# A change to a kernel

A Trainium2 kernel in raw Bass. Each change is traced through the code before it is run; then its result is given, and at the end why.

## The inputs

From the reference program:

~~~python
D_MODEL = 1024
BATCH = 1
SEQ = 512
DEPTH = 2
CTX_LEN = 256
GRID_W = 64
N_EVEN = (DEPTH + 1) // 2
N_ODD = DEPTH // 2
EPS = 1e-6
D_FOURIER = D_MODEL // 2
N_FOURIER_GROUPS = 4
FOURIER_GROUP_DIM = D_FOURIER // N_FOURIER_GROUPS
D_HYENA = D_MODEL // 2
HYENA_EMB_DIM = 33
HYENA_BANDS = (HYENA_EMB_DIM - 1) // 2
HYENA_FILTER_WIDTH = 64
HYENA_TARGET = 1e-2
HYENA_FAST_DECAY_PCT = 0.3
HYENA_SLOW_DECAY_PCT = 1.5
HYENA_MIN_DECAY = math.log(HYENA_TARGET) / HYENA_FAST_DECAY_PCT
HYENA_MAX_DECAY = math.log(HYENA_TARGET) / HYENA_SLOW_DECAY_PCT
MLA_HEADS = 16
Q_LORA_RANK = 256
KV_LORA_RANK = 128
QK_NOPE_DIM = 64
QK_ROPE_DIM = 32
V_HEAD_DIM = 64
QK_HEAD_DIM = QK_NOPE_DIM + QK_ROPE_DIM
ROPE_THETA = 10000.0
Q_BLOCK = 128
D_FF = 2816
N_MEM = 256
DA_HEADS = 4
DA_HEAD_DIM = 64
DA_V_DIM = 2 * DA_HEAD_DIM
DA_WIDTH = DA_HEADS * DA_V_DIM
HG_HEADS = 4
HG_DK = 128
HG_DV = 128
HG_WIDTH = HG_HEADS * HG_DV
HG_CHUNK = 64
HG_MIN_FORGET = 1e-20
MX_HEADS = 4
CONV_W = 3
def setup_inputs(seed=0):
    out = dict(first_inputs(seed))
    for name, value in second_inputs(seed + 1).items():
        if name != "x":
            out[name + "_2"] = value
    return out
def setup_inputs(seed=0):
    import zlib
    import numpy as np
    out = dict(_drawn_inputs(seed))
    spreads = {}
    factors = {'ctx': 3.252,
     'norm1': 7.996,
     'norm2': 33.733,
     'b_mod': 3.244,
     'ffn_conv_b': 64.0,
     'hy_conv_b': 8.0,
     'hy_filt_b1': 8.0,
     'hy_filt_b2': 8.0,
     'hy_filt_b3': 8.0,
     'hy_freq': 8.0,
     'mla_q_a_norm': 63.108,
     'mla_kv_a_norm': 64.0,
     'mla_q_norm': 58.258,
     'mla_k_norm': 64.0,
     'da_lambda_2': 3.129,
     'da_norm_g_2': 33.149,
     'hg_lb_fwd_2': 8.0,
     'hg_lb_bwd_2': 8.0,
     'hg_norm_g_2': 29.293,
     'conv_b_2': 6.651,
     'mem_2': 4.727,
     'w_mem_kv_2': 4.661}
    for name, (base, spread) in spreads.items():
        noise = np.random.default_rng([zlib.crc32(name.encode()), seed]).standard_normal(out[name].shape)
        drawn = base * np.exp(spread * noise) if base else spread * noise
        out[name] = __import__('jax').numpy.asarray(drawn.astype(out[name].dtype))
    for name, factor in factors.items():
        out[name] = (out[name] * factor).astype(out[name].dtype)
    return out
~~~

## The kernel

This version passes the check below. Parts that the changes do not touch are left out, as marked.

~~~python
import math
from contextlib import ExitStack
from functools import partial
from itertools import chain, count
import numpy as np
import concourse.bass as bass
from concourse import mybir
ALU = mybir.AluOpType
ACT = mybir.ActivationFunctionType
AX = mybir.AxisListType.X
F32 = mybir.dt.float32
F32R = mybir.dt.float32r
# ... lines 13 to 15 left out
S = 512
SC = 256
DFF = 2816
FT = DFF // 128
EPS = 1e-6
# ... lines 21 to 31 stand in the diff
               ("ffn_conv_b", 44), ("hy_conv_w", 36), ("hy_conv_b", 12), ("hy_bias", 4),
               ("mla_q_a_norm", 2), ("mla_kv_a_norm", 1), ("ln_in_g_2", 8), ("ln_in_b_2", 8),
               ("hg_lb_fwd_2", 8), ("hg_lb_bwd_2", 8), ("ln1_g_2", 16), ("ln1_b_2", 16),
               ("conv_w_2", 264), ("conv_b_2", 88), ("ln2_g_2", 16), ("ln2_b_2", 16),
               ("filt", 4)]:
    PCOLS[_n] = _at
    _at += _w
NP = _at
ROWS = {"mla_q_norm": 0, "mla_k_norm": 96, "da_norm_g_2": 192, "hg_norm_g_2": 448, "da_lambda_2": 704}
NROW = 1216
class Steps:
# ... lines 43 to 45 left out
    def up(self, *key):
        self.n += 1
        if key:
            assert Steps.counted or key not in self.value, key
            self.value[key] = self.n
        return self.sem, 1
    def at(self, *key):
        if not Steps.counted:
            return self.sem, self.value.get(key, 0)
        return self.sem, self.value[key]
    def now(self):
        return self.sem, self.n
# ... lines 58 to 68 left out
class Banks:
# ... lines 70 to 73 left out
        self.turn, self.holder, self.kept = list(range(8)), [None] * 8, set()
        self.place, self.former, self.pools = {}, {}, {}
    def claim(self, pool, n):
        self.pools[pool] = [x for x in self.turn if x not in self.kept][:n]
        self.kept.update(self.pools[pool])
    def take_in(self, pool, *key):
        b = self.pools[pool].pop(0)
        self.pools[pool].append(b)
        self.former[key], self.holder[b], self.place[key] = self.holder[b], key, b
        return b
    def release(self, pool):
        for b in self.pools.pop(pool):
            self.kept.discard(b)
            self.turn.remove(b)
            self.turn.append(b)
    def take(self, *key):
        b = next(x for x in self.turn if x not in self.kept)
        self.turn.remove(b)
        self.turn.append(b)
        self.former[key], self.holder[b] = self.holder[b], key
        self.place[key] = b
        return b
# ... lines 96 to 103 left out
    def emptied(self, key, steps, *name):
        up = steps.up(*name)
        self.empty[key] = (steps.sem, steps.n)
        return up
    def free(self, *key):
        before = self.former[key]
        if before is None:
            return None, 0
        return self.empty[before] if Steps.counted else (None, 0)
# ... lines 113 to 117 left out
class Engine:
    def __init__(self, e):
        self.e, self.met = e, {}
    def wait_ge(self, sem, value):
        if value > self.met.get(id(sem), 0):
            self.met[id(sem)] = value
            self.e.wait_ge(sem, value)
# ... lines 125 to 139 left out
        self.copy, self.activation, self.mul = e.copy, e.activation, e.mul
# ... lines 141 to 143 left out
        self.tensor_tensor, self.tensor_copy, self.memset = e.tensor_tensor, e.tensor_copy, e.memset
class Ring:
# ... lines 146 to 151 stand in the diff
    def raw(self, src, n, parts=128):
        if self.n == len(self.order):
            self.order.append((src, parts, n))
        self.n += 1
        return self.n - 1
# ... lines 157 to 163 stand in the diff
        self.ask(self.p + SPLITS)
        return self.p - 1
    def here(self, name):
        at = self.beside.setdefault(self.n, [])
        if name not in at:
            at.append(name)
    def ap(self, r):
        src, parts, n = self.order[r]
        return self.tile[0:parts, r % SLOTS, 0:n]
    def landed(self, r):
        return self.sems[r % SLOTS], 16 * (r // SLOTS + 1)
    def frees(self, r, steps, *name):
        up = steps.up(*name)
        self.freed[r] = (steps.sem, steps.n)
        return up
    def frees_too(self, r, steps):
        self.freed[r] = (steps.sem, steps.n)
class Parts:
    def __init__(self, high, low):
        self.high, self.low = high, low
# ... lines 184 to 187 left out
        self.key, self.units = key, units
        self.last, self.kt = units[-1][0], units[-1][2]
class Linear:
    def __init__(self, ring, name):
        self.ring, self.name, self.groups = ring, name, []
    def group(self, key, srcs):
        units = []
        for src, n, k0, k1 in srcs:
# ... lines 196 to 199 left out
    def rows(self, src, n0, n1, kt, per=8, k0=0, kind="n"):
        for n in range(n0, n1):
            self.group((kind, n) if kind != "n" else n,
                       [(src[n][:, (k0 + a) * 128:(k0 + min(a + per, kt)) * 128], (min(a + per, kt) - a) * 128,
                         a, min(a + per, kt)) for a in range(0, kt, per)])
        return self
    def crossed(self, src, n, kt, per):
        units = [[] for _ in range(n)]
# ... lines 208 to 214 left out
    for _ in gen:
        pass
def program(nc, dr, out):
    ctx = ExitStack()
    with ctx:
# ... lines 220 to 223 left out
        X = sb("X", [128, 8, S])
        CX = sb("CX", [128, 8, SC])
        ringt = sb("ring", [128, SLOTS, SLOT])
        pv = sb("pv", [128, NP])
        rows = sb("rows", [128, NROW])
# ... lines 229 to 236 left out
        T = sb("T", [128, NT, 512])
        WH = sb("WH", [128, SPLITS, SLOT], F32R)
        WL = sb("WL", [128, SPLITS, SLOT], F32R)
        base = (nc.sbuf_base + 31) // 32 * 32
        slab = sb("slab", [128, ARENA + 8])
        AR = nc.alloc_sbuf_tensor_at("AR", [128, ARENA], F32, offset=base)
# ... lines 243 to 258 stand in the diff
        def ps(*key):
            return PS[bank.place[key]]
        def col(name, i, parts=128):
            return pv[0:parts, PCOLS[name] + i:PCOLS[name] + i + 1]
# ... lines 263 to 273 left out
        def hx(k):
# ... lines 275 to 280 left out
            return [(dr[name][lead][c][q], 1024, 2 * q, 2 * q + 2) for q in range(4)]
        def ffn_plan(name, wname, dname, i, nst):
# ... lines 283 to 289 stand in the diff
                if p + 1 < len(sizes):
# ... lines 291 to 296 stand in the diff
        L_out = Linear(ring, "fh_out").rows(dr["fh_w_out"], 0, 8, 8)
        L_ffn0 = ffn_plan("ffn0", "ffn_w_up", "ffn_w_down", 0, 2)
        L_a = Linear(ring, "mla_a").rows(dr["mla_w_a"], 0, 3, 8)
        L_o = Linear(ring, "mla_o").rows(dr["mla_w_o"], 0, 8, 8)
        L_ffn1 = ffn_plan("ffn1", "ffn_w_up", "ffn_w_down", 1, 1)
        L_tok, L_mq, L_hg, L_hv, L_mix, L_ffb = [], [], [], [], [], []
        for l_ in range(2):
# ... lines 304 to 308 left out
            L_hg.append(Linear(ring, f"hg{l_}").rows(dr["w_in_feat"][l_], 0, 12, 8))
            t_ = Linear(ring, f"hv{l_}")
            for c_ in (3, 4):
# ... lines 312 to 336 stand in the diff
                ring.rest += 1
# ... lines 338 to 347 stand in the diff
            opened = []
            for g in pair:
                streams = ins(g)
# ... lines 351 to 353 left out
            for k in range(pair[0].kt):
                c = slice(k * 128, k * 128 + 128)
                for g, streams, bs, p in opened:
                    if k == 0:
                        pe.wait_ge(*low_done(p))
                    for i, (get, N, ready) in enumerate(streams):
# ... lines 360 to 362 left out
                        pe.wait_ge(*ready.high(k))
                        pe.matmul(o, WH[:, p % SPLITS, c], get(k)[0], k == 0, False)
                        pe.matmul(o, WL[:, p % SPLITS, c], get(k)[0], False, False)
                for g, streams, bs, p in opened:
                    for i, (get, N, ready) in enumerate(streams):
                        pe.wait_ge(*ready.low(k))
                        m = pe.matmul(PS[bs[i]][:, 0:N], WH[:, p % SPLITS, c], get(k)[1], False, k == g.kt - 1)
                    if k == g.kt - 1:
                        m.then_inc(*split.pe.up("used", p))
                yield
        def unit_pe(pe, L, g, unit, streams, bs, order=None):
            p, k0, k1 = unit
# ... lines 375 to 377 left out
            for k in order:
                c = slice((k - k0) * 128, (k - k0) * 128 + 128)
                high, low = WH[:, p % SPLITS, c], WL[:, p % SPLITS, c]
                first, last = k0 == 0 and k == order[0], k1 == g.kt and k == order[-1]
                for i, (get, N, ready) in enumerate(streams):
                    o = PS[bs[i]][:, 0:N]
                    xh, xl = get(k)
# ... lines 385 to 411 left out
        def linear_pe(pe, L, ins, beside=None, groups=None, front=0):
# ... lines 413 to 520 left out
        COLUMNS = {"in": [(c, j) for c in (4, 5, 6) for j in range(4)],
# ... lines 522 to 633 left out
                pool.tensor_copy(T[:, acc, 0:N], src).then_inc(*nm.g.up("add", name, k))
            else:
                pool.wait_ge(*nm.g.at("add", name, k - 1))
                pool.tensor_tensor(T[:, acc, 0:N], T[:, acc, 0:N], src, ALU.add).then_inc(*nm.g.up("add", name, k))
# ... lines 638 to 642 left out
        def whole_pe(pe, name, N, at, shared=None):
# ... lines 644 to 653 left out
            dve.tensor_scalar(T[:, r, 0:N], ps("sum", name)[:, 0:N], 1.0 / DD, eps, ALU.mult,
                              ALU.add).then_inc(*bank.emptied(("sum", name), nm.v, "ms", name))
# ... lines 656 to 681 left out
            def low(j):
                k, s = items[j]
                if in_pool(sts, k, s, inplace):
                    return
                hi, lo = sts[s].parts(k)
                dve.wait_ge(*nm.a.at("high", name, j))
                dve.scalar_tensor_tensor(lo, part_d(sts, j, k, s, inplace), sts[s].bias(k), hi, ALU.add,
                                         ALU.subtract).then_inc(*nm.v.up("low", name, j))
# ... lines 690 to 698 left out
                root = ps("whole", q.name)[:, 0:q.N] if q.r is None else T[:, q.r, 0:q.N]
# ... lines 700 to 750 left out
        def ln_sums_a(act, q, n, done):
            if n == 0:
                act.activation(spare[:, :], ones[:, 0:1], ACT.Sqrt).then_inc(*nm.a.up())
            act.wait_ge(*done)
            if n >= 2:
                act.wait_ge(*nm.g.at("add", q.name + "2", n - 2))
            act.activation(T[:, 4 + n % 2, :], X[:, n, :], ACT.Square).then_inc(*nm.a.up("square", q.name, n))
        def ln_sums_g(pool, q, n, done):
            if n < 7:
                gather_g(pool, q.name, n, 6, X[:, n, :], S, done)
                gather_g(pool, q.name + "2", n, 7, T[:, 4 + n % 2, :], S, nm.a.at("square", q.name, n))
# ... lines 762 to 786 left out
            dve.scalar_tensor_tensor(t, ps("sum", q.name)[:, 0:128], 1.0 / D, T[:, 2, 0:128], ALU.mult,
                                     ALU.subtract).then_inc(*bank.emptied(("sum", q.name), nm.v))
# ... lines 789 to 794 left out
        def mean_a(act, q):
            act.wait_ge(*nm.pe.at("first total", q.name))
            act.activation(T[:, 2, 0:128], ps("first", q.name)[:, 0:128], ACT.Square, scale=1.0 / D).then_inc(
                *bank.emptied(("first", q.name), nm.a, "square of mean", q.name))
            root_a(act, q.name, 128, 0)
            act.wait_ge(*nm.pe.at("mean", q.name))
            act.mul(T[:, 1, :], ps("mean", q.name)[:, :], 1.0 / D).then_inc(*nm.a.up("mean", q.name))
        def ln_g(pool, q):
            for k in range(OFF, 8):
                pool.wait_ge(*nm.a.at("mean", q.name))
                pool.tensor_tensor(X[:, k, :], X[:, k, :], T[:, 1, :], ALU.subtract).then_inc(*nm.g.up("off", q.name, k))
# ... lines 806 to 841 left out
        def conv_a(act, steps, name, dst, src, w1, b):
            act.activation(dst, src, ACT.Identity, scale=w1, bias=b).then_inc(*steps.up("conv", *name))
# ... lines 844 to 953 left out
        ORDER = ((0, 0), (0, 1), (1, 0))
# ... lines 955 to 1106 left out
            dve.reciprocal(sm[:, 192:200], ps("sizes")[:, 0:8]).then_inc(*bank.emptied(("sizes",), hy.v, "rn"))
# ... lines 1108 to 1342 left out
        def out_v(dve):
            for k in range(4, 8):
                for s in range(2):
                    hi, lo = halves[s](k)
                    dve.wait_ge(*trn.a.at("y", k, s))
                    dve.tensor_tensor(lo, y_of(k, s), hi, ALU.subtract).then_inc(*trn.v.up("low", k, s))
            for g in L_out.groups:
                residual_v(dve, L_out, g, g.key, 2, 0, 2)
        def out_g(pool):
            for s in (1, 0):
                for k in range(4):
                    hi, lo = halves[s](k)
                    pool.wait_ge(*trn.a.at("y", k, s))
                    pool.tensor_tensor(lo, y_of(k, s), hi, ALU.subtract).then_inc(*trn.g.up("low", k, s))
            for g in L_out.groups:
                rest_to(pool, g.last + 2)
                residual_g(pool, g.key, ["n1x", "n1c"])
            rest_to(pool, g.last + 3)
# ... lines 1361 to 1367 stand in the diff
        def gate_tile(L, n, s, val_conv):
            N = (S, SC)[s]
            return T[:, (2 * n + s) % 4 if L.nst == 2 else n % 2 if val_conv else n % 4, 0:N]
        def ffn_pe(pe, L, ready, beside=None):
            def ins(g):
                if g.key[0] == "up":
                    return [(halves[s], (S, SC)[s], ready(s)) for s in range(L.nst)]
                o = L.bounds[g.key[0]]
                return [(lambda k, s=s: hidden(L, o + k, s), (S, SC)[s],
                         lambda k, s=s: [fw.v.at("low", L.name, o + k, s)]) for s in range(L.nst)]
            linear_pe(pe, L, ins, beside, front=2)
        def ffn_a(act, L, cw, cb, val_conv, down_a, end=lambda: None, beside=iter(())):
            slots = 8 if L.nst == 2 else 12
            for x, g in enumerate(L.groups):
# ... lines 1382 to 1384 left out
                kind, nn = g.key
# ... lines 1386 to 1388 left out
                n, val = nn // 2, nn % 2
# ... lines 1390 to 1413 left out
        def ffn_v(dve, L, cw, val_conv, down_v, beside=iter(())):
# ... lines 1415 to 1433 left out
                        dve.tensor_tensor(d, d, d2, ALU.mult).then_inc(*fw.v.up("gated", L.name, n, s))
# ... lines 1435 to 1445 left out
        def ffn_g(pool, L, down_g, end=lambda: None):
# ... lines 1447 to 1452 left out
        def is_final(L, g):
            return g.key[0] == len(L.sizes) - 1
        def ffn1_v(dve, L, beside=iter(())):
            def down(dve, L, g):
                residual_v(dve, L, g, g.key[1], 5, L.i, L.nst)
            ffn_v(dve, L, lambda j, n: col("ffn_conv_w", 66 * L.i + 22 * j + n), False, down, beside)
        def ffn1_a(act, L, sums, beside=iter(())):
            def down(act, L, g):
                if is_final(L, g):
                    residual_a(act, L, g, g.key[1], sums)
# ... lines 1463 to 1465 left out
            def down(pool, L, g):
                if is_final(L, g):
                    residual_g(pool, g.key[1], sums)
            ffn_g(pool, L, down)
        def last_ffn_a(act, L, q, cw, cb, val_conv, beside=iter(())):
            def down(act, L, g):
                if is_final(L, g):
                    ln_sums_a(act, q, g.key[1], lin.v.at("res", L.name, g.key, 0))
            ffn_a(act, L, cw, cb, val_conv, down, lambda: mean_a(act, q), beside)
        def last_ffn_g(pool, L, q):
            def down(pool, L, g):
                if is_final(L, g):
                    ln_sums_g(pool, q, g.key[1], lin.v.at("res", L.name, g.key, 0))
            ffn_g(pool, L, down, lambda: ln_g(pool, q))
# ... lines 1480 to 1502 left out
            def ready(s):
                return parts_done("n2", sts, s)
# ... lines 1505 to 1902 left out
        def latent(heads, last_mod, front, turn, back, values, high, banks=lambda: None, end=lambda i: None):
# ... lines 1904 to 1984 left out
            def high(k):
                if k:
                    lat_low_v(dve, k - 1)
# ... lines 1988 to 1992 left out
            def high(k):
                if k < 6:
                    lat_high_a(act, k)
# ... lines 1996 to 2114 left out
        def ln_a(act, q, between=lambda: None, casts=0):
# ... lines 2116 to 2375 left out
        TOTS = {1: 4096, 2: 8192, 4: 4096, 8: 5632, 16: 6400, 32: 26624, 64: 26816, 128: 26912}
# ... lines 2377 to 2729 left out
        def mix_pe(pe, l):
            L, streams = L_mix[l], [(mixed, S, lambda k: [trn.v.at("mix", l, k)])]
# ... lines 2732 to 2755 left out
        def mix_g(pool, l, q):
            rest_to(pool, L_mix[l].groups[0].units[0][0] + 2)
            for g in L_mix[l].groups:
                rest_to(pool, g.last + 2)
# ... lines 2760 to 2772 stand in the diff
        ins_of = [ln_in, ln_2[0]]
        def tensor(pe):
            pe.wait_ge(*lds["ident"])
            pe.wait_ge(*st0.g.at("ones"))
# ... lines 2777 to 2801 left out
            for l in range(2):
                ready = parts_done(ins_of[l].name, [ins_of[l]], 0, True)
# ... lines 2804 to 2820 left out
                ln_pe(pe, ln_1[l], lin.v.at("res", L_mix[l].name, 7, 0))
                if l == 0:
                    mem_keys_pe(pe, 1, lambda: whole_pe(pe, ln_1[0].name, S, 0))
# ... lines 2824 to 2836 stand in the diff
            dve.wait_ge(*lds["masks"])
            dve.tensor_copy(masks[:, :], buf(20480, 640).bitcast(I32)).then_inc(*st0.v.up("masks"))
# ... lines 2839 to 2941 left out
        def gpsimd(pool):
            pool.memset(cs[:, :, :], 0.0).then_inc(*st0.g.up("zero"))
            pool.memset(ones[:, :], 1.0).then_inc(*st0.g.up("ones"))
# ... lines 2945 to 2958 left out
            for l in range(2):
# ... lines 2960 to 2962 left out
                rest_to(pool, g.last + 3)
                recur_in_g(pool, l)
# ... lines 2965 to 2971 stand in the diff
            sp.dma_start(X[:, :, :], dr["xT"]).then_inc(*lds["x"])
            sp.dma_start(CX[:, :, :], dr["ctxT"]).then_inc(*lds["cx"])
            sp.dma_start(buf(20480, 640).bitcast(I32), dr["masks"]).then_inc(*lds["masks"])
            for r in range(len(ring.order) + 1):
                for name in ring.beside.get(r, ()):
                    if name == "inputs":
                        sp.dma_start(rows[:, :], dr["rows"]).then_inc(*lds["rows"])
# ... lines 2979 to 2981 left out
                        sp.dma_start(wf[0:64, :], dr["filt_w"]).then_inc(*lds["fw"])
                        sp.dma_start(tabs, dr["rope1f"].rearrange("p (a b) -> p a b", a=4)).then_inc(*lds["rope"])
                    elif name == "cond in":
                        sp.wait_ge(*nm.a.at("high", "n0", 15))
                        sp.wait_ge(*nm.v.at("low", "n0", 14))
                        sp.wait_ge(*nm.g.at("low", "n0", 15))
# ... lines 2988 to 3047 left out
    for L in (S, SC):
# ... lines 3049 to 3062 left out
    for s_, L in enumerate((S, SC)):
# ... lines 3064 to 3111 left out
    arr["rows"] = _np.tile(_np.concatenate([a[n].reshape(-1) for n in ROWS])[None, :], (128, 1))
# ... lines 3113 to 3120 left out
    fw = _np.zeros((64, 192), _np.float32)
# ... lines 3122 to 3146 left out
    arr["w_down"] = tiled(a["w_down_2"])
    nc = _bacc.Bacc("TRN2", target_bir_lowering=False, num_devices=1, dynamic_dma_scratch_size=1024)
    arrays, dr = {}, {}
# ... lines 3150 to 3152 left out
        dr[name] = nc.dram_tensor(f"in_{name}", v.shape, _mybir.dt.from_np(v.dtype), kind="ExternalInput").ap()
# ... lines 3154 to 3158 left out
~~~

## The check

Each version is built for the chip and then run in the instruction-level simulator with its race detector on. The run must end, and the outputs must be finite and agree with the reference within bounds. A version can fail by a data race, a semaphore race, a deadlock, NaN or inf, wrong values, a read of memory that it has not written, or a refusal by the build. The simulator fills memory that was never written with NaN and refuses most reads of bytes that still belong to an earlier tile. The race detector takes semaphore waits and drains, with what follows from them, as order. Queue order serves between TensorE's matmuls and transposes, except in the row-tile case below; on another engine it does not order a compute instruction's write after an earlier compute instruction's read, whatever the distance. It also counts as data races, when nothing orders them, two engines on one PSUM bank and 32-partition quadrant, reads included; two matmuls from different row tiles of one tiling mode into one bank and quadrant; and two Pool instructions in which different Q7 cores both read or both write the same 16 partitions, the cores being counted from each operand's start partition. A wait on an engine's compute instruction covers its earlier compute instructions. Most reads of SBUF or PSUM bytes last written under another tensor's name are refused, padding included.

## Change 1, to the kernel above

~~~diff
--- before.py
+++ after.py
@@ -21,11 +21,12 @@
 LN_EPS = 1e-5
 GUESS = 1597463007.0
 ALPHA = 4.0 ** 0.25
-SLOTS = 9
+SLOTS = 8
 SPLITS = 3
 SLOT = 1024
 NT = 8
-ARENA = 27200
+ARENA = 28224
+FRONT = 2
 PCOLS = {}
 _at = 0
 for _n, _w in [("c", 8), ("c_ctx", 8), ("norm1", 16), ("norm2", 16), ("b_mod", 96), ("ffn_conv_w", 132),
@@ -146,6 +147,7 @@
     def __init__(self, tile, sems):
         self.tile, self.sems, self.splits = tile, sems, []
         self.order, self.place, self.freed, self.beside = [], {}, {}, {}
+        self.made, self.carried, self.named = {}, {}, {}
         self.start()
     def start(self):
         self.n, self.p, self.asked, self.cast, self.rest = 0, 0, 0, 0, 0
@@ -157,7 +159,10 @@
     def ask(self, upto):
         while self.asked < min(upto, len(self.splits)):
             src, n = self.splits[self.asked]
-            self.place[self.asked] = self.raw(src, n)
+            for key, tile in self.carried.get(self.asked, ()):
+                self.named[key] = self.raw(tile, SLOT)
+            if src is not None:
+                self.place[self.asked] = self.raw(src, n)
             self.asked += 1
     def next(self):
         self.p += 1
@@ -243,16 +248,19 @@
         FR = nc.alloc_sbuf_tensor_at("FR", [128, 12, 2, 512], F32R, offset=base)
         HX = nc.alloc_sbuf_tensor_at("HX", [128, 8, 2, S], F32R, offset=base + 4 * 12288)
         HC = nc.alloc_sbuf_tensor_at("HC", [128, 8, 2, SC], F32R, offset=base + 4 * 20480)
+        XF = [nc.alloc_sbuf_tensor_at(f"XF{k}", [128, 2, 4, 256], F32R, offset=base + 4 * o)
+              for k, o in enumerate((10240, 20480, 22528, 25600))]
         PS = [ctx.enter_context(nc.psum_tensor(f"ps{i}", [128, 512], F32)) for i in range(8)]
         bank = Banks()
         ring = Ring(ringt, [sem(f"ring{i}_landed") for i in range(SLOTS)])
         works = {}
         for w_ in ("split", "mod", "norm", "lin", "filt", "four", "hyena", "ffn", "mla", "att", "turn", "da", "mem",
-                   "hgrn", "start"):
+                   "hgrn", "start", "seven"):
             works[w_] = Work(sem, w_)
         split, mod, nm, lin, filt, four = (works[x] for x in ("split", "mod", "norm", "lin", "filt", "four"))
         hy, fw, mla, att, trn, da, mem, hg, st0 = (works[x] for x in ("hyena", "ffn", "mla", "att", "turn", "da", "mem",
                                                                      "hgrn", "start"))
+        sv = works["seven"]
         lds = {}
         for x in ("pv", "ident", "x", "cx", "rows", "masks", "pos", "invf", "z", "fw", "rope", "cond in", "cond late", "mem0", "mem1"):
             lds[x] = (sem(f"{x}_landed"), 16)
@@ -283,7 +291,7 @@
             sizes = [6, 6, 5, 5] if nst == 2 else [11, 11]
             L = Linear(ring, name)
             L.sizes, L.bounds, L.nst, L.i = sizes, [sum(sizes[:p]) for p in range(len(sizes) + 1)], nst, i
-            L.down_last = []
+            L.down_last, L.slots = [], 12 if nst == 1 else 8
             up, down = dr[wname][i], dr[dname][i]
             for p in range(len(sizes)):
                 L.rows(up, 2 * (L.bounds[p] + (p > 0)), 2 * L.bounds[p + 1], 8, kind="up")
@@ -291,6 +299,42 @@
                     L.rows(up, 2 * L.bounds[p + 1], 2 * L.bounds[p + 1] + 2, 8, kind="up")
                 L.rows(down, 0, 8, sizes[p], per=6, k0=L.bounds[p], kind=p)
                 L.down_last.append(L.groups[-1].last)
+            return L
+        def seven_plan(name, wname, dname, i):
+            L = Linear(ring, name)
+            L.sizes, L.nst, L.i, L.slots = [3, 4, 5, 5, 5], 1, i, 10
+            L.bounds = [sum(L.sizes[:p]) for p in range(len(L.sizes) + 1)]
+            up, down = dr[wname][i], dr[dname][i]
+            L.rows(up, 0, 2 * FRONT, 8, kind="up")
+            L.unit, L.downs, L.down_last = {}, {}, []
+            def made(kind, j, n, loads=()):
+                p = L.unit[kind, j] = len(ring.splits)
+                ring.splits.append((None, n))
+                ring.made[p] = (L, kind, j)
+                if loads:
+                    ring.carried[p] = [((L.name, x), up[x]) for j_ in loads for x in (2 * j_, 2 * j_ + 1)]
+            rows = [(x, n) for x in range(len(L.sizes)) for n in range(8)]
+            def some(at, n):
+                for _ in range(n):
+                    x, row = rows.pop(0)
+                    L.rows(down, row, row + 1, L.sizes[x], per=6, k0=L.bounds[x], kind=x)
+                    L.downs.setdefault(at, []).append(L.groups[-1])
+                    if row == 7:
+                        L.down_last.append(L.groups[-1].last)
+            after = dict(zip(range(4, 22), (2, 2, 2, 2, 2, 2, 2, 1, 1, 2, 2, 2, 1, 1, 1, 1, 1, 1)))
+            for j in range(FRONT, FT + 1):
+                if j < FT:
+                    made("11", j, 512, range(j, min(j + 2, FT)) if j == FRONT else range(j + 1, min(j + 2, FT)))
+                if j > FRONT:
+                    made("3 12", j - 1, 1024)
+                if j < FT:
+                    made("1 2", j, 1024)
+                else:
+                    some("between", 1)
+                if j > FRONT:
+                    made("4 22", j - 1, 1024)
+                some(j, after.get(j, 0))
+            some("end", len(rows))
             return L
         L_in = Linear(ring, "fh_in").rows(dr["fh_w_in"], 0, 2, 8)
         L_in.rows(dr["fh_w_in"], 4, 16, 8).rows(dr["fh_w_in"], 2, 4, 8)
@@ -312,25 +356,50 @@
                 t_.group(c_, chunk("w_in_tok", l_, c_))
             L_hv.append(t_)
             L_mix.append(Linear(ring, f"mix{l_}").crossed(dr["w_out"][l_], 2, 12, 6).rows(dr["w_out"][l_], 2, 8, 12, per=6))
-            L_ffb.append(ffn_plan(f"ffb{l_}", "w_up", "w_down", l_, 1))
+            L_ffb.append(seven_plan(f"ffb{l_}", "w_up", "w_down", l_))
         in_vector = {p + 2 for t_ in L_hv for g_ in t_.groups for p, _, _ in g_.units}
+        in_vector |= {p for p, (_, kind, _) in ring.made.items() if kind == "1 2"}
+        def raw_tiles(L, j):
+            return ring.named.get((L.name, 2 * j), 0), ring.named.get((L.name, 2 * j + 1), 0)
+        def unit_source(p):
+            if p not in ring.made:
+                r = ring.place.get(p, 0)
+                return ring.ap(r), ring.landed(r)
+            L, kind, j = ring.made[p]
+            gate, val = raw_tiles(L, j)
+            if kind == "11":
+                return ring.ap(gate)[:, 0:512], ring.landed(gate)
+            if kind == "3 12":
+                return ring.ap(gate), sv.v.at("sum 3", L.name, j)
+            if kind == "1 2":
+                return T[:, 4:6, :].rearrange("p a b -> p (a b)"), sv.v.at("sum 2", L.name, j)
+            return ring.ap(val), sv.v.at("sum 4", L.name, j)
+        def low_up(steps, p):
+            if p not in ring.made:
+                return ring.frees(ring.place.get(p, 0), steps, "low", p)
+            up = steps.up("low", p)
+            L, kind, j = ring.made[p]
+            if kind == "4 22":
+                for r in raw_tiles(L, j):
+                    ring.frees_too(r, steps)
+            return up
         def low_done(p):
             return (split.v if p in in_vector else split.g).at("low", p)
         def rest_v(dve, p):
-            n, r = ring.splits[p][1], ring.place.get(p, 0)
+            n = ring.splits[p][1]
             dve.wait_ge(*split.a.at("high", p))
-            dve.tensor_tensor(WL[:, p % SPLITS, 0:n], ring.ap(r), WH[:, p % SPLITS, 0:n],
-                              ALU.subtract).then_inc(*ring.frees(r, split.v, "low", p))
+            dve.tensor_tensor(WL[:, p % SPLITS, 0:n], unit_source(p)[0], WH[:, p % SPLITS, 0:n],
+                              ALU.subtract).then_inc(*low_up(split.v, p))
         def cast_to(act, upto):
             while ring.cast <= min(upto, len(ring.splits) - 1):
                 p = ring.cast
                 ring.cast += 1
                 n = ring.splits[p][1]
-                r = ring.place.get(p, 0)
-                act.wait_ge(*ring.landed(r))
+                src, ready = unit_source(p)
+                act.wait_ge(*ready)
                 if p >= SPLITS:
                     act.wait_ge(*split.pe.at("used", p - SPLITS))
-                act.copy(WH[:, p % SPLITS, 0:n], ring.ap(r)).then_inc(*split.a.up("high", p))
+                act.copy(WH[:, p % SPLITS, 0:n], src).then_inc(*split.a.up("high", p))
         def rest_to(pool, upto):
             while ring.rest <= min(upto, len(ring.splits) - 1):
                 p = ring.rest
@@ -338,10 +407,9 @@
                 if p in in_vector:
                     continue
                 n = ring.splits[p][1]
-                r = ring.place.get(p, 0)
                 pool.wait_ge(*split.a.at("high", p))
-                pool.tensor_tensor(WL[:, p % SPLITS, 0:n], ring.ap(r), WH[:, p % SPLITS, 0:n],
-                                   ALU.subtract).then_inc(*ring.frees(r, split.g, "low", p))
+                pool.tensor_tensor(WL[:, p % SPLITS, 0:n], unit_source(p)[0], WH[:, p % SPLITS, 0:n],
+                                   ALU.subtract).then_inc(*low_up(split.g, p))
         def pair_pe(pe, L, ins, pair):
             last_of(pair_pieces_pe(pe, L, ins, pair))
         def pair_pieces_pe(pe, L, ins, pair):
@@ -1361,7 +1429,7 @@
         F2 = FR[:, :, :, :].rearrange("p a b c -> p (a b c)").rearrange("p (s x) -> p s x", s=8)
         def hidden(L, n, s):
             if L.nst == 1:
-                return FR[:, n % 12, 0, :], FR[:, n % 12, 1, :]
+                return FR[:, n % L.slots, 0, :], FR[:, n % L.slots, 1, :]
             if s == 0:
                 return F2[:, n % 8, 0:512], F2[:, n % 8, 512:1024]
             return F2[:, n % 8, 1024:1280], F2[:, n % 8, 1280:1536]
@@ -2760,13 +2828,292 @@
                 ln_sums_g(pool, q, g.key, lin.v.at("res", L_mix[l].name, g.key, 0))
             ln_g(pool, q)
             rest_to(pool, g.last + 3)
+        BLOCKS = X[:, :, :].rearrange("p a (h b) -> p (a h) b", h=2)
+        RAWF = buf(6144, 4, 1024)
+        F1, F3, F2S, F4 = range(4)
+        def raw_form(k, f, n=1):
+            return RAWF[:, k, f * 256:(f + n) * 256]
+        def forms_v(dve, q):
+            for k in range(4):
+                dve.wait_ge(*nm.a.at("kept", q.name, k + 4))
+                b12, b21, b22 = BLOCKS[:, 2 * k + 1, :], BLOCKS[:, 2 * k + 8, :], BLOCKS[:, 2 * k + 9, :]
+                dve.tensor_tensor(raw_form(k, F1, 2).rearrange("p (a b) -> p a b", a=2), BLOCKS[:, 2 * k:2 * k + 10:9, :],
+                                  b12.unsqueeze(1).to_broadcast([128, 2, 256]), ALU.subtract).then_inc(*sv.v.up())
+                dve.wait_ge(*sv.v.now())
+                dve.scalar_tensor_tensor(raw_form(k, F2S), raw_form(k, F1), -1.0, b22, ALU.mult,
+                                         ALU.subtract).then_inc(*sv.v.up())
+                dve.wait_ge(*sv.v.now())
+                dve.scalar_tensor_tensor(raw_form(k, F4), raw_form(k, F2S), -1.0, b21, ALU.mult,
+                                         ALU.subtract).then_inc(*sv.v.up("forms", q.name, k))
+        def forms_a(act, q):
+            for k in range(4):
+                act.wait_ge(*sv.v.at("forms", q.name, k))
+                act.copy(XF[k][:, 0, :, :].rearrange("p a b -> p (a b)"), raw_form(k, 0, 4)).then_inc(
+                    *sv.a.up("forms", q.name, k))
+        def forms_g(pool, q):
+            for k in range(4):
+                pool.wait_ge(*sv.a.at("forms", q.name, k))
+                pool.tensor_tensor(XF[k][:, 1, :, :].rearrange("p a b -> p (a b)"), raw_form(k, 0, 4),
+                                   XF[k][:, 0, :, :].rearrange("p a b -> p (a b)"), ALU.subtract).then_inc(
+                    *sv.g.up("forms", q.name, k))
+        def block_of(r, c):
+            return lambda k: (HX[:, k + 4 * r, 0, c * 256:c * 256 + 256], HX[:, k + 4 * r, 1, c * 256:c * 256 + 256])
+        def form_of(f):
+            return lambda k: (XF[k][:, 0, f, :], XF[k][:, 1, f, :])
+        def product_pe(pe, p, at, out, x, ready=None, opens=None):
+            for k in range(4):
+                c = slice(at + k * 128, at + k * 128 + 128)
+                high, low = WH[:, p % SPLITS, c], WL[:, p % SPLITS, c]
+                xh, xl = x(k)
+                if ready is not None:
+                    for done in ready(k):
+                        pe.wait_ge(*done)
+                if k == 0 and opens == "whole bank":
+                    pe.matmul(out[0], high, HX[:, 0, 0, :], True, False)
+                else:
+                    pe.matmul(out[1], high, xh, k == 0 and opens == "half", False)
+                pe.matmul(out[1], high, xl, False, False)
+                m = pe.matmul(out[1], low, xh, False, k == 3)
+            return m
+        def left(b):
+            return PS[b][:, :], PS[b][:, 0:256]
+        def right(b):
+            return PS[b][:, :], PS[b][:, 256:512]
+        def seven_pe(pe, L, q, ready):
+            name = L.name
+            def formed(k):
+                return [sv.g.at("forms", q.name, k)]
+            def begin(kind, j):
+                p = L.unit[kind, j]
+                assert ring.next() == p
+                pe.wait_ge(*low_done(p))
+                return p
+            def down(g):
+                o = L.bounds[g.key[0]]
+                streams = [(lambda k: hidden(L, o + k, 0), S, lambda k: [fw.v.at("low", name, o + k, 0)])]
+                bs = [bank.take(name, g.key, 0)]
+                for unit in g.units:
+                    unit_pe(pe, L, g, unit, streams, bs)
+            ups = [g for g in L.groups if g.key[0] == "up"]
+            linear_pe(pe, L, lambda g: [(hx, S, ready)], groups=ups, front=2)
+            bank.claim("gate", 3)
+            bank.claim("val", 2)
+            bank.claim("five", 1)
+            A, B, C = {}, {}, {}
+            for i in range(FRONT, FT + 1):
+                j = i - 1
+                if i < FT:
+                    A[i], B[i] = bank.take_in("gate", "gate", name, i), bank.take_in("val", "val", name, i)
+                    C[i] = bank.take_in("five", "five", name, i)
+                    p = begin("11", i)
+                    if i < FRONT + 2:
+                        pe.wait_ge(*bank.free("val", name, i))
+                        pe.matmul(PS[B[i]][:, :], WH[:, p % SPLITS, 0:128], HX[:, 0, 0, :], True, True)
+                    pe.wait_ge(*bank.free("gate", name, i))
+                    product_pe(pe, p, 0, left(A[i]), block_of(0, 0), None, "whole bank").then_inc(*split.pe.up("used", p))
+                if j >= FRONT:
+                    p = begin("3 12", j)
+                    pe.wait_ge(*sv.a.at("copy 2", name, j))
+                    product_pe(pe, p, 0, right(B[j]), form_of(F3), formed).then_inc(*sv.pe.up("product 7", name, j))
+                    product_pe(pe, p, 512, left(A[j]), block_of(1, 0)).then_inc(*split.pe.up("used", p))
+                if i < FT:
+                    p = begin("1 2", i)
+                    pe.wait_ge(*bank.free("five", name, i))
+                    product_pe(pe, p, 0, left(C[i]), form_of(F1), formed, "half").then_inc(
+                        *sv.pe.up("product 5", name, i))
+                    pe.wait_ge(*sv.a.at("copy 1", name, i))
+                    product_pe(pe, p, 512, right(B[i]), form_of(F2S), formed).then_inc(*split.pe.up("used", p))
+                else:
+                    for g in L.downs["between"]:
+                        down(g)
+                if j >= FRONT:
+                    p = begin("4 22", j)
+                    pe.wait_ge(*sv.v.at("five right", name, j))
+                    product_pe(pe, p, 0, right(A[j]), block_of(1, 1)).then_inc(*sv.pe.up("product 3", name, j))
+                    pe.wait_ge(*sv.a.at("copy 3", name, j))
+                    product_pe(pe, p, 512, left(B[j]), form_of(F4), formed).then_inc(*split.pe.up("used", p))
+                for g in L.downs.get(i, ()):
+                    down(g)
+            for pool in ("five", "val", "gate"):
+                bank.release(pool)
+            for g in L.downs["end"]:
+                down(g)
+        def gate_bank(L, i):
+            return ps("gate", L.name, i)
+        def val_bank(L, i):
+            return ps("val", L.name, i)
+        def five(i):
+            return T[:, 6, i % 2 * 256:i % 2 * 256 + 256]
+        def seven_a(act, L, cw, cb, qf, q):
+            name = L.name
+            def high(n):
+                if n >= L.slots:
+                    x = max(x for x in range(len(L.sizes)) if L.bounds[x] <= n - L.slots)
+                    act.wait_ge(*split.pe.at("used", L.down_last[x]))
+                act.wait_ge(*fw.v.at("gated", name, n, 0))
+                src = T[:, n % 2, :] if n < FRONT else gate_bank(L, n)[:, :]
+                act.copy(hidden(L, n, 0)[0], src).then_inc(*fw.a.up("high", name, n, 0))
+            def used(kind, j):
+                return split.pe.at("used", L.unit[kind, j])
+            def down(g):
+                cast_to(act, g.last + 2)
+                if is_final(L, g):
+                    ln_sums_a(act, q, g.key[1], lin.v.at("res", name, g.key, 0))
+                cast_to(act, g.last + 3)
+            forms_a(act, qf)
+            for g in [g for g in L.groups if g.key[0] == "up"]:
+                n, val = g.key[1] // 2, g.key[1] % 2
+                cast_to(act, g.last + 2)
+                act.wait_ge(*split.pe.at("used", g.last))
+                conv_a(act, fw.a, (name, g.key[1], 0), T[:, 2 * val + n % 2, :], ps(name, g.key, 0)[:, :],
+                       cw(1, n + FT * val), cb(n + FT * val))
+                cast_to(act, g.last + 3)
+                if not val:
+                    act.wait_ge(*fw.v.at("conv", name, 2 * n, 0))
+                    act.activation(T[:, n % 2, :], T[:, n % 2, :], ACT.Silu).then_inc(*fw.a.up("silu", name, n, 0))
+            for i in range(FRONT, FT + 1):
+                j = i - 1
+                if i < FT:
+                    cast_to(act, L.unit["11", i] + 3)
+                high(i - 2)
+                if i < FT:
+                    act.wait_ge(*used("11", i))
+                    if i >= FRONT + 2:
+                        act.wait_ge(*bank.free("val", name, i))
+                    act.copy(val_bank(L, i)[:, 256:512], gate_bank(L, i)[:, 0:256]).then_inc(*sv.a.up("copy 1", name, i))
+                if j >= FRONT:
+                    act.wait_ge(*sv.pe.at("product 7", name, j))
+                    act.copy(val_bank(L, j)[:, 0:256], val_bank(L, j)[:, 256:512]).then_inc(*sv.a.up("copy 3", name, j))
+                    cast_to(act, L.unit["3 12", j] + 3)
+                if i < FT:
+                    act.wait_ge(*sv.pe.at("product 5", name, i))
+                    if i >= FRONT + 2:
+                        act.wait_ge(*sv.v.at("five both", name, i - 2))
+                    act.copy(five(i), ps("five", name, i)[:, 0:256]).then_inc(
+                        *bank.emptied(("five", name, i), sv.a, "copy 5", name, i))
+                    act.wait_ge(*used("1 2", i))
+                    act.copy(gate_bank(L, i)[:, 256:512], val_bank(L, i)[:, 256:512]).then_inc(
+                        *sv.a.up("copy 2", name, i))
+                    cast_to(act, L.unit["1 2", i] + 3)
+                else:
+                    for g in L.downs["between"]:
+                        down(g)
+                if j >= FRONT:
+                    act.wait_ge(*sv.pe.at("product 3", name, j))
+                    act.wait_ge(*fw.v.at("low", name, j - 2, 0))
+                    conv_a(act, fw.a, (name, 2 * j, 0), T[:, j % 2, :], gate_bank(L, j)[:, :], cw(1, j), cb(j))
+                    cast_to(act, L.unit["4 22", j] + 3)
+                    act.wait_ge(*used("4 22", j))
+                    act.wait_ge(*sv.v.at("five both", name, j))
+                    conv_a(act, fw.a, (name, 2 * j + 1, 0), T[:, 2 + j % 2, :], val_bank(L, j)[:, :], cw(1, FT + j),
+                           cb(FT + j))
+                    act.wait_ge(*fw.v.at("conv", name, 2 * j, 0))
+                    act.activation(gate_bank(L, j)[:, :], T[:, j % 2, :], ACT.Silu).then_inc(
+                        *fw.a.up("silu", name, j, 0))
+                for g in L.downs.get(i, ()):
+                    down(g)
+            high(FT - 1)
+            for g in L.downs["end"]:
+                cast_to(act, g.last + 2)
+                if is_final(L, g):
+                    ln_sums_a(act, q, g.key[1], lin.v.at("res", name, g.key, 0))
+            mean_a(act, q)
+            cast_to(act, g.last + 3)
+        def seven_v(dve, L, cw, qf, down_v):
+            name = L.name
+            def taps(n, val, src, key, d):
+                dve.wait_ge(*fw.a.at("conv", name, 2 * n + val, 0))
+                dve.scalar_tensor_tensor(d[:, 1:S], src[:, 0:S - 1], cw(0, FT * val + n), d[:, 1:S], ALU.mult,
+                                         ALU.add).then_inc(*fw.v.up())
+                dve.wait_ge(*fw.v.now())
+                up = fw.v.up("conv", name, 2 * n + val, 0) if key is None else bank.emptied(
+                    key, fw.v, "conv", name, 2 * n + val, 0)
+                dve.scalar_tensor_tensor(d[:, 0:S - 1], src[:, 1:S], cw(2, FT * val + n), d[:, 0:S - 1], ALU.mult,
+                                         ALU.add).then_inc(*up)
+            def low(n):
+                hi, lo = hidden(L, n, 0)
+                dve.wait_ge(*fw.a.at("high", name, n, 0))
+                if n < FRONT:
+                    dve.tensor_tensor(lo, T[:, n % 2, :], hi, ALU.subtract).then_inc(*fw.v.up("low", name, n, 0))
+                else:
+                    dve.tensor_tensor(lo, gate_bank(L, n)[:, :], hi, ALU.subtract).then_inc(
+                        *bank.emptied(("gate", name, n), fw.v, "low", name, n, 0))
+            def sums_1_2(j):
+                gate, val = raw_tiles(L, j)
+                dve.wait_ge(*ring.landed(val))
+                dve.tensor_tensor(T[:, 4, :], ring.ap(val)[:, 0:512], ring.ap(val)[:, 512:1024], ALU.add).then_inc(
+                    *sv.v.up("sum 1", name, j))
+                dve.wait_ge(*ring.landed(gate))
+                dve.wait_ge(*sv.v.at("sum 1", name, j))
+                dve.tensor_tensor(T[:, 5, :], T[:, 4, :], ring.ap(gate)[:, 0:512], ALU.add).then_inc(
+                    *sv.v.up("sum 2", name, j))
+            def sums_3_4(j):
+                gate, val = raw_tiles(L, j)
+                dve.wait_ge(*low_done(L.unit["11", j]))
+                dve.tensor_tensor(ring.ap(gate)[:, 0:512], ring.ap(gate)[:, 0:512], ring.ap(val)[:, 0:512],
+                                  ALU.add).then_inc(*sv.v.up("sum 3", name, j))
+                dve.wait_ge(*sv.v.at("sum 3", name, j))
+                dve.tensor_tensor(ring.ap(val)[:, 0:512], T[:, 5, :], ring.ap(gate)[:, 512:1024],
+                                  ALU.add).then_inc(*sv.v.up("sum 4", name, j))
+            sums_1_2(FRONT)
+            forms_v(dve, qf)
+            for n in range(FRONT):
+                for val in range(2):
+                    key = (name, ("up", 2 * n + val), 0)
+                    taps(n, val, ps(*key), key, T[:, 2 * val + n % 2, :])
+                dve.wait_ge(*fw.v.now())
+                dve.wait_ge(*fw.a.at("silu", name, n, 0))
+                dve.tensor_tensor(T[:, n % 2, :], T[:, n % 2, :], T[:, 2 + n % 2, :], ALU.mult).then_inc(
+                    *fw.v.up("gated", name, n, 0))
+            for i in range(FRONT, FT + 1):
+                j = i - 1
+                if i < FT:
+                    rest_v(dve, L.unit["1 2", i])
+                low(i - 2)
+                if j >= FRONT:
+                    dve.wait_ge(*sv.a.at("copy 3", name, j))
+                    dve.wait_ge(*sv.a.at("copy 5", name, j))
+                    dve.tensor_tensor(val_bank(L, j)[:, 256:512], val_bank(L, j)[:, 256:512], five(j), ALU.add).then_inc(
+                        *sv.v.up("five both", name, j))
+                if i < FT:
+                    sums_3_4(i)
+                if i + 1 < FT:
+                    sums_1_2(i + 1)
+                if i < FT:
+                    dve.wait_ge(*sv.a.at("copy 2", name, i))
+                    dve.wait_ge(*sv.a.at("copy 5", name, i))
+                    dve.tensor_tensor(gate_bank(L, i)[:, 256:512], gate_bank(L, i)[:, 256:512], five(i),
+                                      ALU.add).then_inc(*sv.v.up("five right", name, i))
+                else:
+                    for g in L.downs["between"]:
+                        down_v(dve, L, g)
+                if j >= FRONT:
+                    taps(j, 0, gate_bank(L, j), None, T[:, j % 2, :])
+                    taps(j, 1, val_bank(L, j), ("val", name, j), T[:, 2 + j % 2, :])
+                    dve.wait_ge(*fw.v.now())
+                    dve.wait_ge(*fw.a.at("silu", name, j, 0))
+                    dve.scalar_tensor_tensor(gate_bank(L, j)[:, :], T[:, 2 + j % 2, :], -1.0, gate_bank(L, j)[:, :],
+                                             ALU.mult, ALU.mult).then_inc(*fw.v.up("gated", name, j, 0))
+                for g in L.downs.get(i, ()):
+                    down_v(dve, L, g)
+            low(FT - 1)
+            for g in L.downs["end"]:
+                down_v(dve, L, g)
+        def seven_g(pool, L, qf, q):
+            forms_g(pool, qf)
+            for g in L.downs["end"]:
+                rest_to(pool, g.last + 2)
+                if is_final(L, g):
+                    ln_sums_g(pool, q, g.key[1], lin.v.at("res", L.name, g.key, 0))
+            ln_g(pool, q)
+            rest_to(pool, g.last + 3)
         def ffb_v(dve, l, kept):
             def down(dve, L, g):
                 plus_v(dve, L, g, g.key[1], g.key[0] == 0, kept)
-            ffn_v(dve, L_ffb[l], lambda j, n: col("conv_w_2", 132 * l + 44 * j + n), True, down)
+            seven_v(dve, L_ffb[l], lambda j, n: col("conv_w_2", 132 * l + 44 * j + n), ln_1[l], down)
         def ffb_a(act, l):
-            last_ffn_a(act, L_ffb[l], ln_2[l], lambda j, n: col("conv_w_2", 132 * l + 44 * j + n),
-                       lambda n: col("conv_b_2", 44 * l + n), True)
+            seven_a(act, L_ffb[l], lambda j, n: col("conv_w_2", 132 * l + 44 * j + n),
+                    lambda n: col("conv_b_2", 44 * l + n), ln_1[l], ln_2[l])
         ln_in = ln_stream("ln_in", "ln_in_g_2", "ln_in_b_2", 0)
         ln_1 = [ln_stream(f"ln1_{l}", "ln1_g_2", "ln1_b_2", 8 * l) for l in range(2)]
         ln_2 = [ln_stream(f"ln2_{l}", "ln2_g_2", "ln2_b_2", 8 * l) for l in range(2)]
@@ -2824,13 +3171,16 @@
                 else:
                     whole_pe(pe, ln_1[1].name, S, 0)
                 ready1 = parts_done(ln_1[l].name, [ln_1[l]], 0, True)
-                ffn_pe(pe, L_ffb[l], lambda s: ready1)
+                seven_pe(pe, L_ffb[l], ln_1[l], ready1)
                 ln_pe(pe, ln_2[l], lin.v.at("res", L_ffb[l].name, L_ffb[l].groups[-1].key, 0))
                 if l == 0:
                     mem_values_pe(pe, 1, lambda: whole_pe(pe, ln_2[0].name, S, 0))
             whole_pe(pe, ln_2[1].name, S, 0)
         def vector(dve):
             dve.wait_ge(*lds["pv"])
+            for l in range(2):
+                b = pv[:, PCOLS["conv_b_2"] + 44 * l + FT + FRONT:PCOLS["conv_b_2"] + 44 * l + 2 * FT]
+                dve.tensor_scalar(b, b, -1.0, None, ALU.mult).then_inc(*st0.v.up("bias", l))
             dve.wait_ge(*lds["ident"])
             dve.tensor_reduce(pick[:, :], ident[:, :].rearrange("p (g s) -> p s g", g=4), AX,
                               ALU.add).then_inc(*mod.v.up("pick"))
@@ -2965,7 +3315,7 @@
                 none_ = Nothing()
                 recurrence(none_, none_, lambda lev, h: level_g(pool, l, lev, h), none_, none_, lambda h: iter(()), none_)
                 mix_g(pool, l, ln_1[l])
-                last_ffn_g(pool, L_ffb[l], ln_2[l])
+                seven_g(pool, L_ffb[l], ln_1[l], ln_2[l])
         def sync(sp):
             sp.dma_start(pv[:, :], dr["pv"]).then_inc(*lds["pv"])
             sp.dma_start(ident[:, :], dr["ident"]).then_inc(*lds["ident"])
~~~

### Trace

1. The hunks in order.
- Constants: `SLOTS` 9→8, `ARENA` 27200→28224, new `FRONT = 2`.
- `Ring`: `made`, `carried` and `named`; `ask` now loads carried tiles and skips units whose source is None.
- Allocations: four `XF` tensors inside the arena, a new semaphore set "seven" (`sv`), and one ring semaphore fewer.
- `ffn_plan` gains `L.slots` and its return. `seven_plan` orders units "11", "3 12", "1 2", "4 22" and the down rows in `ring.splits`.
- `in_vector`, `unit_source`, `low_up`, `rest_v`, `cast_to` and `rest_to` are adapted to made units (WH, WL, T[4:6], ring tiles).
- `hidden` takes its modulus from `L.slots`.
- New `forms_*` and `seven_pe/a/v/g` use pools "gate" (3 banks), "val" (2) and "five" (1), T rows 0 to 6, and X and HX blocks. They replace the second program's feed-forward.
- The vector queue negates part of `conv_b_2` in `pv`; the tensor and gpsimd queues call the new functions.

2. Space. The ring loses one slot of 1024 × 4 = 4096 bytes per partition. The slab gains (28224 − 27200) × 4 = 4096 bytes. The sum is unchanged. The last `XF` starts at word 25600 and holds 2 × 4 × 256 = 2048 words, ending at 27648, below 28224. `RAWF` covers words 6144 to 10239 and `FR` with ten slots ends at 10240, exactly where `XF[0]` begins. No overrun.

3. Operand legality. "five both" reads one PSUM tensor (`val_bank`) and one SBUF tensor (`five(j)`). The gated product reads T from SBUF and `gate_bank` from PSUM. `low(n)` reads `gate_bank` and an SBUF half. Each vector instruction has at most one PSUM tensor input, as the Trainium skill's PSUM page requires. Pool touches only SBUF here. The three claimed pools take six banks, leaving two for down rows.

4. Are the raw tiles overwritten while still being read? `sum 3` writes gate[0:512]. Its readers are the cast of "11" and its low part, both closed by `dve.wait_ge(*low_done(L.unit["11", j]))`, since Pool's low follows ACT's high. `sum 2` also read it on the vector queue, where queue order does not suffice. `rest_v(dve, L.unit["1 2", i])` waits for the high of "1 2", and that cast waited for `sum 2`. The chain closes it. `sum 4` writes val[0:512] after waiting for `sum 3`, which covers the earlier reads.

5. T[4:6] reuse in a middle trip, i = 10. `sums_1_2(11)` writes T[4], read by `rest_v` of "1 2" 10. Between them the queue waits for `sum 3` of 10, a later vector instruction, so the read is over. T[5] is read by `sum 4` of 10, and `sum 2` of 11 waits for `sum 1` of 11, issued after it. Ordered.

6. Ring supply with eight slots, i = 10. Each trip adds two carried tiles and two down tiles, so tile 11 needs the slots of tile 9, freed by the low of "4 22" 9. Its high comes in ACT's first call of trip 10, `cast_to(act, L.unit["11", i] + 3)`, because the four units of a normal trip are "11" i, "3 12" i−1, "1 2" i, "4 22" i−1. That needs `sum 4` of 9, made in vector trip 9, and the use of "11" 10. No cycle in a middle trip.

7. The first trip has a different unit order, so the same `+ 3` needs its own count. Let u = `L.unit["11", 2]`. For j = 2 the plan skips `made("3 12", ...)` and `made("4 22", ...)`, because `j > FRONT` is false. It makes "11" 2 = u and "1 2" 2 = u + 1, and `after.get(2, 0)` adds nothing. For j = 3 it makes "11" 3 = u + 2, then "3 12" 2 = u + 3, "1 2" 3 = u + 4 and "4 22" 2 = u + 5. So at i = 2 the offset reaches "3 12" 2, where a middle trip reaches "4 22" i−1.

8. What does ACT wait for there? After the last up group (`g.last` = u − 1), `cast_to(act, g.last + 3)` has cast up to u + 2. The loop then opens with `cast_to(act, L.unit["11", i] + 3)`, with upto = u + 3. `cast_to` runs while `ring.cast <= upto`, so it includes u + 3. `unit_source` returns for "3 12" the wait `sv.v.at("sum 3", L.name, j)` with j = 2. ACT therefore stops until `sum 3` of 2 exists. Only after this call does ACT issue `high(i - 2)` = `high(0)`.

9. Can the vector queue reach `sum 3` of 2 first? Its only writer is `sums_3_4(2)`. In `seven_v` the trip i = 2 runs `rest_v(dve, L.unit["1 2", 2])`, whose high at u + 1 is already cast, then `low(i - 2)` = `low(0)`. That begins with `dve.wait_ge(*fw.a.at("high", name, n, 0))` for n = 0. `sums_3_4(2)` stands after it. No earlier call makes `sum 3`: the head runs `sums_1_2(FRONT)`, `forms_v` and the `range(FRONT)` loop of taps and gated products.

10. Is either wait already satisfied by another increment? "high" for n = 0 is counted on `fw.a` after the up groups' convs and the silu of n = 1. Waiting for that count needs `high(0)` itself. "sum 3" on `sv.v` lies after `sum 1`, `sum 2` and the twelve increments of `forms_v`, and nothing else increments `sv.v` before it in this layer. Both waits are therefore real. ACT waits on vector's `sum 3` 2, and vector waits on ACT's `high(0)`. Both queues are in order, so neither passes its wait. The cycle is closed.

11. Do PE or Pool break it? PE can run "11" 2 from its ready halves, and "11" 3 and "1 2" 2 only as far as their copies from ACT allow. Neither queue increments `sv.v` or `fw.a`. At i = 3, `+ 3` gives "4 22" 2, whose `sum 4` belongs to the earlier vector trip, so only the first trip closes on itself.

12. Weighing. Space, operands, tile overwrites and the middle-trip supply close. The ACT and vector cycle at i = 2 of layer 0 holds on every schedule and depends on no left-out line. It stops the program before any output of the second program. The forecast is a deadlock.

Verdict before the run: it deadlocks (chance of passing: 4 in 100).

### Result

The version deadlocked.

~~~text
DeadlockException: Deadlock detected!
simulate(): machine quiescent with 56 timeline(s) still parked — deadlock:
  core 0 I-12263: parked on SemWait { wait: SyncWait { sync_type: semaphore, id: 170, ant_name: Some("seven_scalar"), wait_mode: sem_ge_imm, wait_value: Some(5), wait_reg: None }, receive_overhead_ns: 29 }
  core 0 I-1
~~~

## Trying a fix

Steps 7 to 10 found it. On `seven_scalar`, four `forms` increments precede `copy 1` of 2, the fifth, which ACT never reaches. The first trip needs `+ 2`. Two PSUM overlaps behind it are mended: PE's second products in "3 12" and "4 22" against `five right` and `five both`.

~~~diff
--- before.py
+++ after.py
@@ -2916,4 +2916,5 @@
                     pe.wait_ge(*sv.a.at("copy 2", name, j))
                     product_pe(pe, p, 0, right(B[j]), form_of(F3), formed).then_inc(*sv.pe.up("product 7", name, j))
+                    pe.wait_ge(*sv.v.at("five right", name, j))
                     product_pe(pe, p, 512, left(A[j]), block_of(1, 0)).then_inc(*split.pe.up("used", p))
                 if i < FT:
@@ -2932,4 +2933,5 @@
                     product_pe(pe, p, 0, right(A[j]), block_of(1, 1)).then_inc(*sv.pe.up("product 3", name, j))
                     pe.wait_ge(*sv.a.at("copy 3", name, j))
+                    pe.wait_ge(*sv.v.at("five both", name, j))
                     product_pe(pe, p, 512, left(B[j]), form_of(F4), formed).then_inc(*split.pe.up("used", p))
                 for g in L.downs.get(i, ()):
@@ -2975,5 +2977,5 @@
                 j = i - 1
                 if i < FT:
-                    cast_to(act, L.unit["11", i] + 3)
+                    cast_to(act, L.unit["11", i] + (3 if i > FRONT else 2))
                 high(i - 2)
                 if i < FT:
~~~

At i = 2 ACT casts nothing beyond u + 2, so `high(0)` releases `low(0)` and then `sum 3`; the later `"1 2" + 3` call casts u + 3. The added PE waits name vector work that needs only earlier products, so they close no cycle. `copy 2` and `copy 3` alone did not order those bank accesses. Left-out arena uses around `XF` and `RAWF` may still race, which keeps the forecast moderate. Chance of passing: 57 in 100.

The patched version passed the check.

The pass confirms the patch as a whole; it was not run on a chip. It cures the cycle and keeps the change. The two added PE waits were not tested alone, and no run showed a race there; each orders a PE product after the vector instruction on the same bank in every trip, which no printed wait did before. "needs only earlier products" is false: `five both` also follows `rest_v` of the trip's "1 2" and `low(i - 2)`, both behind ACT. The older `five right` wait in "4 22" is now redundant.

## Why change 1 failed

The deciding rule comes from the code: in-order queues must not hold waits that only each other's later instructions satisfy. Before the change, `cast_to` waited only for `ring.landed` and for PE's "used", so casting ahead never waited directly on a vector result, though a slot freed by `rest_v` could stand behind a landing; the cast of a made unit such as "3 12" waits on a vector sum itself. A chip would hang too, since the Trainium skill's page on debugging hangs lists an unsatisfiable set of semaphore waits as a cause.

The trace in hindsight. The forecast was right; steps 7 to 10 decided it. Step 6 is false in "Each trip adds two carried tiles and two down tiles": `after` gives one down row in trips 11, 12 and 16 to 21, and `some` adds none in trips 2 and 3. The carried tiles vary too: trip 2 carries four and trip 21 none. Its count for i = 10 holds. Step 11 is false in saying PE can run "11" 3 in part: PE stops at `copy 1` of 2 in trip 2, before it begins "11" 3. Step 1 is false in saying that `ffn_plan` gains its return: the diff only shows it so, since the old `return L` now ends `seven_plan`. None of these touches the cycle. The trace never tested PE's `left(A[j])` product against vector's "five right" on the same gate bank; for j = 2, for one, no printed wait orders them before that product. Nor did it test PE's `left(B[j])` product in "4 22" against vector's "five both" on the same val bank, where PE waits only for "copy 3". The patched version adds both orders. Whether either pair races without them was not run.

To carry over. When a fixed look-ahead such as `+ 3` runs over a unit order that skips entries in its first trip, recount which unit it reaches there, and check that the wait it adds does not depend on something the same queue issues later.
